# A change to a kernel

A Trainium2 kernel in Tile. Each change is traced through the code before it is run; then its result is given, and at the end why.

## The inputs

From the reference program:

~~~python
D_MODEL = 1024
BATCH = 1
SEQ = 256
DEPTH = 1
CHUNK = 64
Q_BLOCK = 128
EPS = 1e-6
DA_HEADS = 8
DA_HEAD_DIM = 64
DA_WIDTH = DA_HEADS * 2 * DA_HEAD_DIM
ROPE_THETA = 10000.0
ML_HEADS = 4
ML_WIDTH = D_MODEL
ML_HEAD_DIM = ML_WIDTH // ML_HEADS
CONV_WIDTH = 4
D_FF = 2816
FFN_RES = 0.5
N_MOD = 9
DEPTH_2 = 2
N_A_LAYERS = DEPTH_2 // 2
N_B_LAYERS = DEPTH_2 - N_A_LAYERS
A_HEADS = 8
A_HEAD_DIM = 128
A_WIDTH = A_HEADS * A_HEAD_DIM
A_CONV = 4
A_CHUNK = 64
B_HEADS = 16
B_GROUPS = 2
B_HPG = B_HEADS // B_GROUPS
B_HEAD_DIM = 64
B_WIDTH = B_HEADS * B_HEAD_DIM
N_BRANCH = 3
L_CMP = 32
CMP_STRIDE = 16
CMP_HIDDEN = 256
L_SLC = 64
N_SEL = 16
WINDOW = 512
Q_BLOCK_2 = 64
NUM_BUCKETS = 32
MAX_DISTANCE = 128
NEG_INF = -1e30
SEL_BOOST = 1e9
_drawn_inputs = setup_inputs
def setup_inputs(seed=0):
    out = dict(first_inputs(seed))
    for name, value in second_inputs(seed + 1).items():
        if name != "x":
            out[name + "_2"] = value
    return out
def setup_inputs(seed=0):
    import zlib
    import numpy as np
    out = dict(_drawn_inputs(seed))
    spreads = {}
    factors = {'lambda_q1': 8.0,
     'lambda_q2': 2.896,
     'g_subln': 4.116,
     'conv_b': 7.572,
     'ml_skip': 7.213,
     'g_mlnorm': 6.043,
     'g_ff2': 2.91,
     'rel_bias_2': 5.956,
     'ada_b_2': 3.386,
     'norm_g_2': 8.0,
     'a_onorm_g_2': 8.0,
     'kv_norm_g_2': 8.0,
     'cmp_pos_k_2': 8.0,
     'cmp_pos_v_2': 8.0,
     'cmp_k_w1_2': 4.665,
     'cmp_k_w2_2': 4.783,
     'final_g_2': 2.9}
    for name, (base, spread) in spreads.items():
        noise = np.random.default_rng([zlib.crc32(name.encode()), seed]).standard_normal(out[name].shape)
        drawn = base * np.exp(spread * noise) if base else spread * noise
        out[name] = __import__('jax').numpy.asarray(drawn.astype(out[name].dtype))
    for name, factor in factors.items():
        out[name] = (out[name] * factor).astype(out[name].dtype)
    return out
~~~

## The kernel

This version passes the check below. Parts that the changes do not touch are left out, as marked.

~~~python
import math
from contextlib import ExitStack, contextmanager, nullcontext
import numpy as np
import concourse.bass as bass
import concourse.tile as tile
from concourse import mybir
from concourse._compat import with_exitstack
F32 = mybir.dt.float32
F32R = mybir.dt.float32r
AF = mybir.ActivationFunctionType
OP = mybir.AluOpType
AX = mybir.AxisListType.X
P = 128
T = 256
D = 1024
KD = D // P
FF = 2816
KF = FF // P
NEG = -1e30
# ... lines 20 to 22 left out
def _stream(w):
    w = np.asarray(w)
    k, n = w.shape[0] // P, w.shape[1] // P
    if k == KD:
        t = w.reshape(k, P, n // 2, 2, P).transpose(2, 0, 3, 1, 4)
    else:
        t = w.reshape(k, P, n, P).transpose(2, 0, 1, 3)
    t = t.reshape(n * k, P, P)
    return np.ascontiguousarray(t.reshape(-1, 16, P, P).transpose(0, 2, 1, 3).reshape(-1, P, 16 * P))
def _wide(w, nc_, kc):
    w = np.asarray(w)
    k, n = w.shape[0] // P, w.shape[1]
    t = w.reshape(k // kc, kc, P, n // nc_, nc_).transpose(3, 0, 2, 1, 4)
    return np.ascontiguousarray(t.reshape(-1, P, kc * nc_))
# ... lines 37 to 48 left out
def _pad(v, at=0):
# ... lines 50 to 52 left out
def _constants():
# ... lines 54 to 58 left out
    cos, sin = np.cos(ang).astype(np.float32), np.sin(ang).astype(np.float32)
    c["cos"] = np.tile(cos, (4, 1))
# ... lines 61 to 65 left out
        same = (i[:, None] // (2 * b) == i[None, :] // (2 * b))
# ... lines 67 to 69 left out
    c["id16"] = np.tile(np.eye(16).reshape(1, 256), (P, 1))
    c["sel8"] = i[:, None] % 32 == np.arange(8)[None, :]
# ... lines 72 to 74 left out
    c["cok"] = ok.T.reshape(2, P, 16).transpose(1, 0, 2).reshape(P, 32)
    c["cneg"] = np.where(c["cok"] > 0, 0.0, NEG)
    c["bd"] = 0.5 * (i[:, None] // 16 == np.arange(8)[None, :])
    c["gsel"] = np.concatenate([i[:, None] % 32 == 4 + np.arange(32)[None, :], i[:, None] % 32 == np.arange(4)[None, :]],
# ... lines 79 to 85 stand in the diff
    nf = np.maximum(n, 1).astype(np.float32)
    large = 16 + (np.log(nf / np.float32(16)) / np.float32(math.log(8.0)) * np.float32(16)).astype(np.int32)
    return np.where(n < 16, n, np.minimum(large, 31))
def _bias_constants():
    d = 255 - np.arange(384)
    hot = (_bucket(d)[None, :] == np.arange(32)[:, None]) & (d >= 0)
    neg = np.where(d < 0, -NEG, 0.0)
    dc = np.arange(T)[None, :] - (16 * np.arange(15)[:, None] + 31)
    hc = (_bucket(dc)[None] == np.arange(32)[:, None, None]) & (dc >= 0)
    hcp = np.zeros((4, 32, 4, T), np.float32)
    for j in range(15):
# ... lines 97 to 103 stand in the diff
for _n, _w in CST_SPEC:
    CST[_n] = (_o, _w)
    _o += _w
NCST = _o
ADA_ORDER = [2, 4, 3, 5, 7, 6, 8, 10, 9, 11, 13, 12, 14]
def pack(inp):
    g = {k: np.asarray(v) for k, v in inp.items()}
    a = {}
    a["xT"] = np.ascontiguousarray(g["x"][0].T.reshape(KD, P, T).transpose(1, 0, 2))
    def col(*ws):
        return np.concatenate(ws, 1)
    for s in "12":
        wg = g[f"w{s}_gate"][0].reshape(D, KF, P)
        wu = g[f"w{s}_up"][0].reshape(D, KF, P)
# ... lines 118 to 130 left out
    wif = g["w_if"][0].reshape(3 * KD, P, 8)
# ... lines 132 to 141 left out
    a["wba"] = np.ascontiguousarray(ba.reshape(KD, P, P).transpose(1, 0, 2).reshape(1, P, KD * P))
    q, k, v = (aw[:, 1024 * i:1024 * i + 1024].reshape(D, 8, P) for i in range(3))
# ... lines 144 to 147 left out
    a["wqkv"] = _stream(np.concatenate(order, 1))
    a["wz"] = _stream(aw[:, 3072:4096])
    a["wao"] = _stream(g["a_out_w_2"][0])
    kv = g["kv_w_2"].reshape(D, 6, 2, 64)
    a["wkvk"] = _stream(np.concatenate([kv[:, 0].reshape(D, P), kv[:, 1].reshape(D, P), kv[:, 2, 0], kv[:, 4, 0],
                                        kv[:, 2, 1], kv[:, 4, 1]], 1))
# ... lines 154 to 160 stand in the diff
        a["cw1" + n] = np.ascontiguousarray(g[f"cmp_{n}_w1_2"].reshape(2, 8, P, 256).transpose(0, 2, 1, 3)
                                            .reshape(2, P, 2048))
    a["cw2"] = np.ascontiguousarray(np.stack([g["cmp_k_w2_2"], g["cmp_v_w2_2"]]).reshape(2, 2, P, 64)
                                    .transpose(2, 0, 1, 3))
# ... lines 165 to 167 left out
    a["rel"] = rel.reshape(P, 64)
    a["wada"] = np.ascontiguousarray(g["w_ada"][0].T.reshape(72, P, D))
    a["wada2"] = np.ascontiguousarray(g["ada_w_2"].transpose(0, 2, 1).reshape(48, P, D))
    a["cs"] = np.ascontiguousarray(np.concatenate([g["c"], g["c_2"]], 0))
# ... lines 172 to 191 left out
def tile_kernel(ctx: ExitStack, tc: tile.TileContext, a, stages=ALL, dbg=None):
# ... lines 193 to 195 left out
    wp = ctx.enter_context(tc.tile_pool(name="weights", bufs=2))
# ... lines 197 to 201 left out
    def big(sp, name, dt=F32, n=KD, w=T, tag=None):
        return sp.tile([P, n, w], dt, name=name, tag=tag or name)
# ... lines 204 to 207 left out
    def bank(name, ring, shape=(P, 512)):
        i = turn[ring] = turn.get(ring, -1) + 1
        b = rings[ring][i % len(rings[ring])]
        return pp.tile(list(shape), F32, name=name, tag=f"b{b}", bufs=1)
    def mmbank(name="mm", tag="mm"):
        return bank(name, tag, (P, 2, T))
    def pbank(name, tag, bufs, shape=(P, 512)):
        return bank(name, tag, shape)
# ... lines 216 to 222 left out
    last = {}
# ... lines 224 to 228 left out
    def C(n):
        o, w = CST[n]
        t, o0 = next((t_, l_) for l_, r_, t_ in reversed(held) if l_ <= o < r_)
        return t[:, o - o0:o - o0 + w]
# ... lines 233 to 252 left out
    RAW = 5
# ... lines 254 to 260 left out
    def ada_row():
        t = ap.tile([P, D], F32, name="crow")
        src = a["cs"][len(csrc):len(csrc) + 1]
        nc.sync.dma_start(t, bass.AP(tensor=src.tensor, offset=src.offset, ap=[[0, P], [1, D]]))
        csrc.append(t)
    def first_row():
        nc.scalar.activation(epsc, epsc, AF.Silu)
        nc.vector.memset(epsc, EPS)
        c1 = wp.tile([1, D], F32, name="c1", tag="raw", bufs=RAW)
# ... lines 270 to 272 left out
        ps = [bank("pc1", "ot") for _ in range(2)]
# ... lines 274 to 303 left out
        bias = lambda k, w: V("ada_b_2", i // 8 * 8 - 72 + k, w) if l else V("b_ada", i // 8 * 8 + k, w)
# ... lines 305 to 342 left out
    def wblock(src, half=None, behind=()):
# ... lines 344 to 367 left out
        last["PE"] = nc.tensor.matmul(out, wl[:, o:o + P], xh[k], start=False, stop=stop, skip_group_check=True)
    def gemm(src, nblk, x, consumer, kt=KD, tag="mm", order=None, alone=None):
        if kt == KD:
            order = order or list(range(KD))
            for b in range(nblk):
                wb = wblock(src[b])
                if alone and b == nblk - 1:
                    for n in range(2):
                        ps = mmbank(tag=tag)
                        for k in order:
                            mm3(ps[:, 0], wb[k // 4], (2 * (k % 4) + n) * P, x, k, k == order[0], k == order[-1])
                        alone(2 * b + n, ps[:, 0])
                    return
                ps = mmbank(tag=tag)
                for k in order:
                    for n in range(2):
                        mm3(ps[:, n], wb[k // 4], (2 * (k % 4) + n) * P, x, k, k == order[0] and n == 0, k == order[-1])
                consumer(2 * b, ps)
            return
        ps = None
        blk = None
        for t in range(nblk * 16):
            if t % 16 == 0:
                blk = wblock(src[t // 16])
            n, k = divmod(t, kt)
            by_one = alone and n >= nblk * 16 // kt - 2
            if k == 0 and (n % 2 == 0 or by_one):
                ps = mmbank()
            mm3(ps[:, 0 if by_one else n % 2], blk[t % 16 // 8], t % 8 * P, x, k, k == 0, k == kt - 1)
            if k == kt - 1 and by_one:
                alone(n, ps[:, 0])
            elif k == kt - 1 and n % 2 == 1:
                consumer(n - 1, ps)
    def gemm_x(src, nblk, x, consumer):
        xh, xl = x
        for j in range(nblk // 2):
            ps = [mmbank().rearrange("p a b -> p (a b)") for _ in range(2)]
            for b in range(2):
                for hf, (wh, wl) in enumerate(wblock(src[2 * j + b])):
                    for kk in range(2):
                        k = 4 * b + 2 * hf + kk
                        for i, (x_, w_) in enumerate(((xh, wh), (xh, wl), (xl, wh))):
                            for t in range(2):
                                nc.tensor.matmul(ps[t], x_[k][:, t * P:(t + 1) * P], w_[:, kk * 512:(kk + 1) * 512],
                                                 start=(k == 0 and i == 0), stop=(k == KD - 1 and i == 2),
                                                 skip_group_check=True)
            for t in range(2):
                consumer(j, t, ps[t])
# ... lines 416 to 421 left out
    def bcast_cols(ps, r, idx, dst0=0):
        for j, c_ in enumerate(idx):
# ... lines 424 to 444 left out
        ps = pbank("pss", "ss", 1)
# ... lines 446 to 448 left out
    def open_norm(weights=None, ring="ss"):
# ... lines 450 to 466 left out
        def close(ready=None):
            ps = pbank("pss", ring, 1)
            cols = [(n * t + j, t, j) for j in reversed(range(n)) for t in range(2)]
            for x, lastly in ((acc, False), ([acc[n]] * n, True)):
                for o, t, j in cols:
                    nc.tensor.matmul(ps[:, o:o + 1], x[j][:, t * P:(t + 1) * P],
                                     weights(KD - 1) if lastly and j else ones[:, 0:1],
                                     start=not lastly and o == cols[0][0], stop=lastly and o == cols[-1][0],
                                     skip_group_check=True)
# ... lines 476 to 483 left out
    def norm_parts(hh, rb, A, S, name="u", pool=None):
# ... lines 485 to 519 left out
    def after(*engines):
        with ExitStack() as st_:
            for e in engines:
                if e in last:
                    st_.enter_context(tc.issue_after(last[e].ins))
            yield
# ... lines 526 to 528 left out
    def ffn(st, gu, dn, A, S, G, extra=None, head=None, weights=None, silu=None):
        ada_rate[0] = 1.0 if head is not None else 1.4
        sp = st.enter_context(tc.tile_pool(name="ffn", bufs=1))
        rb, _ = rms() if head is None else first_norm(sp, silu)
# ... lines 533 to 577 left out
        gemm(dn, 11, (ghk, glk), kt=KF, **resid(G))
    def mix(st):
        sp = st.enter_context(tc.tile_pool(name="mix", bufs=1))
        wk = st.enter_context(tc.tile_pool(name="mixw", bufs=1))
        rb, _ = rms()
        u = norm_u(h, rb, lambda k: dv("A2", k), lambda k: mod(3, k))
        constants(sp, "cos", "mneg")
        with after("u7D", "u7A"):
# ... lines 586 to 589 left out
            lc = sp.tile([P, 8], F32, name="lc")
            for j in range(2):
                nc.vector.scalar_tensor_tensor(lt, lam4[:, 2 * j], 1.0, lam4[:, 2 * j + 1], op0=OP.mult, op1=OP.mult,
                                               accum_out=lc[:, j:j + 1])
# ... lines 594 to 602 stand in the diff
        nc.sync.dma_start(wif, a["wif"])
        xmh = big(sp, "xmh", F32R)
        xml = big(sp, "xml", F32R)
# ... lines 606 to 608 left out
        def cons_xm(n, ps):
            s2 = slice(n, n + 2)
            nc.scalar.copy(xmh[:, s2], ps)
            nc.vector.tensor_sub(xml[:, s2], ps, xmh[:, s2].bitcast(F32))
            for j in range(2):
                i = n + j
                cv = small("cv", pool=wk, bufs=3, tag="t1")
                nc.scalar.activation(cv, ps[:, j], AF.Identity, bias=V("conv_b", i), scale=V("conv_w", 24 + i))
# ... lines 617 to 622 left out
        qr = [sp.tile([P, T], F32, name=f"qr{i}", tag=f"ya{i}") for i in range(8)]
        kr = [sp.tile([P, T], F32, name=f"kr{i}", tag=f"yb{i}") for i in range(8)]
        def cons_rope(n, ps, dst, scale):
            raw = wk.tile([P, 2, T], F32, name="rraw", bufs=4, tag="t2a")
            nc.scalar.activation(raw, ps, AF.Copy, scale=scale)
            sw = wk.tile([P, 2, T], F32, name="rsw", bufs=3, tag="t2b")
            for b in range(4):
                o = 32 * (b ^ 1)
                nc.scalar.dma_start(sw[32 * b:32 * b + 32], raw[o:o + 32])
            nc.vector.tensor_mul(raw, raw, C("cos")[:, None, :].to_broadcast([P, 2, T]))
            nc.vector.tensor_mul(sw, sw, C("sin")[:, None, :].to_broadcast([P, 2, T]))
            for j in range(2):
                nc.vector.tensor_add(dst[n + j], raw[:, j], sw[:, j])
        ada_rate[0] = 0.2
# ... lines 637 to 643 stand in the diff
        ml = {}
        for typ, nm, tag in ((2, "v", "xm"), (0, "q", "xmh"), (1, "k", "xml")):
            x_ = (tiles(xmh), tiles(xml)) if nm == "v" else (tiles(xch), tiles(xcl))
# ... lines 647 to 649 left out
            for hd in range(4):
                ps = mmbank()
                for k in range(2):
                    for n in range(2):
                        mm3(ps[:, n], w[hd // 2], (hd % 2 * 4 + k * 2 + n) * P, x_, 2 * hd + k, k == 0 and n == 0,
                            k == 1)
                nc.scalar.copy(d_[:, 2 * hd:2 * hd + 2], ps)
        gpp = pbank("gpp", "sc", 2)
# ... lines 658 to 665 left out
        nc.tensor.matmul(gpr[:36, :T], C("gsel"), gpart, start=True, stop=True)
# ... lines 667 to 671 left out
        nc.scalar.activation(r2, r2, AF.Exp, scale=-1.0)
        nc.scalar.activation(r2, r2, AF.Ln, bias=1.0)
# ... lines 674 to 678 left out
        nc.scalar.activation(r2, r2, AF.Exp, scale=-1.0)
# ... lines 680 to 690 left out
        for hd in range(4):
# ... lines 692 to 704 left out
        for hd in range(4):
            pb = pbank("mpb", "ot", 2)
            nc.tensor.matmul(pb[:, :T], C("ident")[0:4, hd:hd + 1].to_broadcast([4, P]), r0, start=True, stop=True)
            w = small("mw", w=384, pool=wk, bufs=4, tag="t2a")
            nc.vector.scalar_tensor_tensor(w[:, 0:T], pb[:, 0:T], mcol[:, hd:hd + 1], C("mneg"), op0=OP.add,
                                           op1=OP.min)
            nc.vector.scalar_tensor_tensor(w[:, T:], pb[:, P:T], mcol[:, 4 + hd:5 + hd], C("mneg")[:, :P], op0=OP.add,
                                           op1=OP.min)
            nc.scalar.activation(w, w, AF.Exp)
            qk = pbank("mqk", "sc", 2)
# ... lines 715 to 731 left out
        for hd in range(4):
            w = ws[hd]
            num = pbank("mnum", "sc", 2, (P, 2, T))
            for e in range(2):
                c0 = hd * T + e * P
                nc.tensor.matmul(num[:, e], vt[:, 0, c0:c0 + P], w[:, 0:T], start=True, stop=False,
                                 skip_group_check=True)
                nc.tensor.matmul(num[:, e, P:], vt[:, 1, c0:c0 + P], w[:, T:], start=False, stop=True,
                                 skip_group_check=True)
            nc.scalar.copy(hcell[:, 2 * hd:2 * hd + 2], num)
# ... lines 742 to 744 left out
            for t in range(2):
                colsum(12 + 4 * t + hd, sq[:, t * P:(t + 1) * P])
        nc.vector.scalar_tensor_tensor(dr, stat[:, 12:20], 1.0 / T, de, op0=OP.mult, op1=OP.add)
# ... lines 748 to 787 stand in the diff
            nc.tensor.matmul(po[:, P:T], va[:, 1, hd * P:(hd + 1) * P], at[:, T:], start=False, stop=True,
                             skip_group_check=True)
            o = sp.tile([P, T], F32, name=f"o32_{hd}", tag=f"ya{hd}")
            nc.scalar.copy(o, po[:, :T])
            sq = small("dsq", pool=wk, bufs=3, tag="t1")
# ... lines 793 to 795 left out
            o32.append(o)
# ... lines 797 to 799 left out
        def gate(d_, i, b):
            gemm(a["wgo"][4 * i + b:4 * i + b + 1], 1, u,
# ... lines 802 to 819 left out
        for hd in range(8):
# ... lines 821 to 825 left out
        for b in range(4):
# ... lines 827 to 832 left out
            for hd in (2 * b, 2 * b + 1):
# ... lines 834 to 837 left out
                yh = sp.tile([P, T], F32R, name=f"yah{hd}", tag=f"yb{hd}")
# ... lines 839 to 865 left out
    def delta(st, fin):
        sp = st.enter_context(tc.tile_pool(name="delta", bufs=1))
        wk = st.enter_context(tc.tile_pool(name="deltaw", bufs=1))
        dp = st.enter_context(tc.tile_pool(name="deltad", bufs=1, space=bass.MemoryType.DRAM))
        NB = 2
        constants(sp, "mneg", "sel8")
        ident = C("ident")
# ... lines 873 to 875 left out
        else:
            rb, _ = rms()
# ... lines 878 to 882 left out
        def cons_qkv(n, ps):
            hd = n // 2
            if hd < 8:
                src = (hd, 8 + hd)
                dst = [q8[:, hd], k8[:, hd]]
            else:
                src = (n, n + 1)
# ... lines 890 to 898 left out
            th = wk.tile([P, 2, T], F32, name="th", bufs=2)
# ... lines 900 to 912 left out
        ps = mmbank()
# ... lines 914 to 982 left out
        def prep(hd):
            q_, k_ = q8[:, hd], k8[:, hd]
# ... lines 985 to 988 left out
            X = wk.tile([P, T], F32, name="X", bufs=2)
# ... lines 990 to 1001 left out
            m_ = sp.tile([P, 2, 2, P], F32, name=f"MA{hd}")
# ... lines 1003 to 1064 left out
        zs = big(sp, "zs")
# ... lines 1066 to 1069 left out
        TU = [wk.tile([P, 2, 2, P], F32, name=f"TU{i}") for i in range(8)]
        for g in range(2):
            hs = range(4 * g, 4 * g + 4)
            if g == 1:
# ... lines 1074 to 1083 left out
                gemm(a["wz"][3:4], 1, u, lambda n, ps: nc.scalar.copy(zs[:, 6 + n:8 + n], ps), tag="ot")
            for hd in hs:
                for c_ in range(2):
                    nc.vector.tensor_mul(TU[hd][:, c_].rearrange("p t (a b) -> p t a b", a=8),
                                         TC[:, :, 8 * g + 4 * c_ + hd % 4, None, :].to_broadcast([P, 2, 8, 16]),
                                         bd16[:, None].to_broadcast([P, 2, 8, 16]))
            for lev in (16, 32):
                for hd in hs:
                    tu = TU[hd]
                    pP = pbank("pP", "sc", 2, (P, 2, P))
                    for c_ in range(2):
                        nc.tensor.matmul(pP[:, c_], MA[hd][:, c_, 0], tu[:, c_, 0], start=True, stop=True)
                    Pm = wk.tile([P, 2, P], F32, name="Pm", bufs=NB)
                    nc.vector.tensor_mul(Pm, pP, C(f"lo{lev}")[:, None, :].to_broadcast([P, 2, P]))
                    pT = pbank("pT", "ot", 2, (P, 2, 2, P))
                    for c_ in range(2):
                        nc.tensor.matmul(pT[:, c_, 0], tu[:, c_, 1], Pm[:, c_], start=True, stop=True)
                        nc.tensor.matmul(pT[:, c_, 1], Pm[:, c_], tu[:, c_, 1], start=True, stop=True)
                    last["tu"] = nc.vector.tensor_sub(tu, tu, pT)
            lo, hi = slice(0, 64), slice(64, P)
            for hd in hs:
                tu = TU[hd]
                pP = pbank("pP", "sc", 2, (P, 2, 64))
                for c_ in range(2):
                    nc.tensor.matmul(pP[hi, c_], MA[hd][lo, c_, 0, hi], tu[lo, c_, 0, lo], start=True, stop=True)
                Pm = wk.tile([P, 2, P], F32, name="Pm", bufs=NB)
                nc.scalar.copy(Pm[hi, :, lo], pP[hi])
                pT = pbank("pT", "ot", 2, (P, 2, 64))
                for c_ in range(2):
                    nc.tensor.matmul(pT[lo, c_], Pm[hi, c_, lo], tu[hi, c_, 1, hi], start=True, stop=True)
                nc.scalar.activation(tu[lo, :, 1, hi], pT[lo], AF.Copy, scale=-1.0)
        vn2 = sp.tile([P, 2, 8, P], F32, name="vn2", tag="q8")
        S1 = [wk.tile([P, 4, P], F32, name="S1", tag="cv", bufs=2) for _ in range(2)]
        def step(left, right, put):
            for g in range(2):
                pn = pbank("pn", "sc", 2, (P, 4, P))
# ... lines 1120 to 1136 left out
        for hd in range(8):
# ... lines 1138 to 1154 left out
        yh, yl = [], []
        for hd in range(8):
# ... lines 1157 to 1169 left out
    dq = ctx.enter_context(tc.tile_pool(name="bias", bufs=1, space=bass.MemoryType.DRAM))
    dTB = dq.tile([16, 16, 384], F32, name="dTB")
    dCB = dq.tile([P, 512], F32, name="dCB")
    def biases(sp):
# ... lines 1174 to 1201 left out
        nc.vector.tensor_scalar(gw[:, 8:16], gw[:, 8:16], EPS, None, op0=OP.add)
# ... lines 1203 to 1205 left out
    def nsa(st):
        sp = st.enter_context(tc.tile_pool(name="nsa", bufs=1))
        wk = st.enter_context(tc.tile_pool(name="nsaw", bufs=1))
        ident = C("ident")
        constants(sp, "cok", "sel30")
        rb, _ = rms([("sq",), ("rmsA", "rmsD"), ("s3A", "s3D"), ("s7A", "s7D")])
        su = norm_u(h, rb, lambda k: V("kv_norm_g_2", k), None, name="s", pool=sp)
        u = norm_u(h, rb, lambda k: dv("A5", k), lambda k: mod(12, k))
# ... lines 1214 to 1220 stand in the diff
                nc.scalar.copy(tmp, ps)
                for g in range(2):
# ... lines 1223 to 1229 stand in the diff
        for hf, (wh, wl) in enumerate(wblock(a["wkvv"][0])):
            for kc in range(4):
                k = 4 * hf + kc
                for i, (x_, w_) in enumerate(((su[0], wh), (su[0], wl), (su[1], wh))):
                    for t in range(2):
                        nc.tensor.matmul(pv[t][:, 0], x_[k][:, t * P:(t + 1) * P], w_[:, kc * T:(kc + 1) * T],
                                         start=(k == 0 and i == 0), stop=(k == KD - 1 and i == 2),
# ... lines 1237 to 1250 stand in the diff
        VB = [sp.tile([P, 8, 64], F32, name=f"VB{g}") for g in range(2)]
# ... lines 1252 to 1258 stand in the diff
                src = bass.AP(tensor=base.tensor, offset=base.offset, ap=[list(base.ap[0]), [2, 16], [16, 15]])
                nc.vector.tensor_add(bl[:, :, 15 * g:15 * g + 15], src,
                                     V("pos_" + "kv"[typ], 0, 16)[:, :, None].to_broadcast([P, 16, 15]))
            bls.append(bl)
        hids = []
        phb = {}
        def compress(typ, half):
            if not half:
                phb[typ] = bank("ph", "ot", (P, T))
            ph = phb[typ]
            for b in (2 * half, 2 * half + 1):
                raw = wp.tile([P, 8 * P], F32, name="raw", tag="raw", bufs=RAW)
                nc.sync.dma_start(raw, a["cw1" + "kv"[typ]][b // 2][:, b % 2 * 8 * P:(b % 2 + 1) * 8 * P])
                for j in range(4):
                    nc.tensor.matmul(ph[32 * j:32 * j + 32], bls[typ][:, 4 * b + j], raw[:, j * T:(j + 1) * T],
# ... lines 1274 to 1280 stand in the diff
                nc.tensor.matmul(pt[:, ht], phs[:, ht * P:(ht + 1) * P], C("sel30"), start=True, stop=True)
            hid = wk.tile([P, 2, 30], F32, name="chid", bufs=2)
            nc.scalar.activation(hid, pt, AF.Tanh, scale=0.5)
            nc.vector.scalar_tensor_tensor(hid, hid, 1.0, pt, op0=OP.add, op1=OP.mult)
            hids.append(hid)
        def expand(typ):
            hid = hids[typ]
            if typ == 0:
                p2 = bank("p2", "sc")
                for o in (0, 64):
                    for ht in range(2):
                        nc.tensor.matmul(p2[o:o + 64, :30], cw2[:, 0, ht], hid[:, ht], start=(ht == 0), stop=(ht == 1))
                    nc.scalar.activation(kc[o:o + 64, :, o // 64, :15],
# ... lines 1294 to 1301 left out
            for g in range(2):
# ... lines 1303 to 1306 left out
                nc.vector.tensor_mul(VB[g], p2[:, None, :64].to_broadcast([P, 8, 64]),
                                     C("bd")[:, :, None].to_broadcast([P, 8, 64]))
        def queries(b):
            gemm(a["wbq"][b:b + 1], 1, u, lambda n, ps: cons_q(2 * b, ps))
        gcol = sp.tile([P, 2, 48], F32, name="gcol")
        rawg = wk.tile([P, KD * 48], F32, name="rawg", tag="w2", bufs=3)
# ... lines 1313 to 1315 left out
        nc.scalar.copy(gh.rearrange("p a b -> p (a b)"), rawg)
        nc.vector.tensor_sub(gl.rearrange("p a b -> p (a b)"), rawg, gh.bitcast(F32).rearrange("p a b -> p (a b)"))
        def gates():
            pg = bank("pg", "sc")
            for k in range(KD):
# ... lines 1321 to 1342 stand in the diff
            if i == 2:
                expand(0)
        gates()
        expand(1)
        nc.scalar.dma_start(CB.rearrange("p a b c -> p (a b c)"), dCB)
        d2a = dTB[0, 0, 0:1]
# ... lines 1349 to 1361 stand in the diff
            nc.vector.tensor_reduce(cs[:, 0], L, AX, OP.max)
            nc.vector.tensor_sub(L, L, b3(cs[:, 0], 16))
            nc.scalar.activation(L, L, AF.Exp)
            nc.vector.tensor_mul(L, L, C("cok")[:, None, 16 * t:16 * t + 16].to_broadcast([P, 16, 16]))
            nc.vector.tensor_reduce(cs[:, 1], L, AX, OP.add)
            nc.vector.tensor_scalar(cs[:, 1], cs[:, 1], 1e-30, None, op0=OP.max)
            nc.vector.reciprocal(cs[:, 2], cs[:, 1])
# ... lines 1369 to 1407 stand in the diff
                pw[b] = mmbank()
            w = wblock(a["wbo"][b], half)[0]
            for k in range(4 * half, 4 * half + 4):
                for n in range(2):
# ... lines 1412 to 1470 stand in the diff
        show("x3", h)
        rb, _ = rms()
        for k in range(KD):
# ... lines 1474 to 1481 left out
    nc.vector.scalar_tensor_tensor(gb, V("b_ada", 8, 8), 1.0, V("g_ff1", 0, 8), op0=OP.add, op1=OP.mult)
    constants(cp, "ident", "ident")
# ... lines 1484 to 1527 left out
~~~

## The check

Each version is built for the chip and then run in the instruction-level simulator with its race detector on. The run must end, and the outputs must be finite and agree with the reference within bounds. A version can fail by a data race, a semaphore race, a deadlock, NaN or inf, wrong values, a read of memory that it has not written, or a refusal by the build. The simulator fills memory that was never written with NaN and refuses most reads of bytes that still belong to an earlier tile. Tile gives a tile its slot at its first write; tiles of one tag take their slots in the order in which the code first writes them, while other ready work may be reordered; a deadlock over slots is found when the kernel is built. The race detector takes semaphore waits and drains, with what follows from them, as order. Queue order serves between TensorE's matmuls and transposes, except in the row-tile case below; on another engine it does not order a compute instruction's write after an earlier compute instruction's read, whatever the distance. It also counts as data races, when nothing orders them, two engines on one PSUM bank and 32-partition quadrant, reads included; two matmuls from different row tiles of one tiling mode into one bank and quadrant; and two Pool instructions in which different Q7 cores both read or both write the same 16 partitions, the cores being counted from each operand's start partition. A wait on an engine's compute instruction covers its earlier compute instructions. Most reads of SBUF or PSUM bytes last written under another tensor's name are refused, padding included.

## Change 1, to the kernel above

~~~diff
--- before.py
+++ after.py
@@ -79,7 +79,7 @@
                                1) & (i[:, None] % 32 < 8)
     c["gsel"][:, 4:32] = False
     c["sel30"] = i[:, None] % 32 == np.arange(30)[None, :]
-    c["cmb"] = np.concatenate([np.eye(64), np.eye(64)], 0)
+    c["dneg"] = np.where((i[:, None] < 64) & (np.arange(T)[None, :] >= 192), -NEG, 0.0)
     return c
 def _bucket(dist):
     n = np.maximum(dist, 0)
@@ -97,7 +97,7 @@
         hcp[j % 4, :, j // 4] = hc[:, j]
     return (hot.astype(np.float32), np.tile(neg[None], (16, 1)).astype(np.float32),
             hcp.reshape(P, 4 * T), dc)
-CST_SPEC = [("ident", P), ("cos", T), ("sin", T), ("cmb", 64), ("gsel", 36), ("mneg", T), ("lo16", P), ("lo32", P),
+CST_SPEC = [("ident", P), ("cos", T), ("sin", T), ("dneg", T), ("gsel", 36), ("mneg", T), ("lo16", P), ("lo32", P),
             ("bd16", P), ("id16", 256), ("sel8", 8), ("cok", 32), ("cneg", 32), ("bd", 8), ("sel30", 30)]
 CST = {}
 _o = 0
@@ -154,7 +154,8 @@
     a["wkvv"] = _wide(np.concatenate([kv[:, 3].reshape(D, P), kv[:, 5].reshape(D, P)], 1), 256, 8)
     bw = g["b_in_w_2"][0]
     a["wbq"] = _stream(bw[:, :1024])
-    a["wbz"] = _wide(bw[:, 1024:4096], 512, 4)
+    z = bw[:, 1024:4096].reshape(D, 3, 8, P)
+    a["wbz"] = _stream(np.concatenate([z[:, 0], z[:, 1:].transpose(0, 2, 1, 3).reshape(D, 16, P)], 1).reshape(D, -1))
     a["wbg"] = _wide(bw[:, 4096:], 48, 8)
     a["wbo"] = _stream(g["b_out_w_2"][0])
     for n in "kv":
@@ -594,9 +595,6 @@
             nc.scalar.activation(lc[:, 2:4], lc[:, 0:2], AF.Exp)
             nc.vector.tensor_sub(lc[:, 4:5], lc[:, 3:4], lc[:, 2:3])
             nc.vector.tensor_scalar(lc[:, 5:6], lc[:, 4:5], -(0.8 - 0.6 * math.exp(0.0)), None, op0=OP.add)
-            nc.vector.memset(lc[0:64, 5:6], 1.0)
-            cmb = sp.tile([P, 64], F32, name="cmbl")
-            nc.vector.tensor_scalar(cmb, C("cmb"), lc[:, 5:6], None, op0=OP.mult)
             gsub = sp.tile([P, 1], F32, name="gsub")
             nc.vector.tensor_scalar(gsub, V("g_subln"), 1.0 - (0.8 - 0.6 * math.exp(0.0)), None, op0=OP.mult)
         wif = sp.tile([P, 24, 32], F32, name="wif")
@@ -637,7 +635,7 @@
         rings["mm"] = [0, 1, 2, 4, 5, 6, 7]
         for b in range(4):
             gemm(a["wxm"][b:b + 1], 1, u, lambda n, ps: cons_xm(2 * b, ps))
-            gemm(a["wqa"][b:b + 1], 1, u, lambda n, ps: cons_rope(2 * b, ps, qr, 0.125))
+            gemm(a["wqa"][b:b + 1], 1, u, lambda n, ps: cons_rope(2 * b, ps, qr, -0.125))
             gemm(a["wka"][b:b + 1], 1, u, lambda n, ps: cons_rope(2 * b, ps, kr, 1.0))
         ada_rate[0] = 1.5
         rings["mm"] = [0, 1, 2]
@@ -748,40 +746,36 @@
         nc.scalar.activation(dr, dr, AF.Sqrt)
         rm = sp.tile([P, 8], F32, name="rm")
         nc.vector.reciprocal(rm, dr)
-        E2 = sp.tile([P, 2, 4, T], F32, name="E2", tag="wif")
-        E = [E2[:, 0], E2[:, 1]]
-        for e in E:
-            nc.vector.memset(e[:, 0, 64:P], 0.0)
-            nc.vector.memset(e[:, 2, 192:T], 0.0)
+        E2 = sp.tile([P, 2, 2, 384], F32, name="E2", tag="wif")
         o32 = []
         def attend(hd):
-            e = E[hd % 2]
+            e = E2[:, hd % 2]
             st_ = small("dst", w=12, pool=wk)
-            for c0, c1 in ((0, 3), (1, 2)):
+            for i, (t, o, ext) in enumerate(((0, 0, P), (1, P, T))):
                 ps = pbank("dsc", "sc", 2)
-                off = {c0: 0, c1: 64 * (c0 + 1)}
-                for c_ in (c0, c1):
-                    ext = 64 * (c_ + 1)
-                    for m in range(2):
-                        r = slice(64 * m, 64 * m + 64)
-                        nc.tensor.matmul(ps[r, off[c_]:off[c_] + ext], qr[hd][r, 64 * c_:64 * c_ + 64],
-                                         kr[hd][r, :ext], start=True, stop=True)
-                for c_ in (c0, c1):
-                    ext = 64 * (c_ + 1)
-                    nc.vector.tensor_reduce(st_[:, c_:c_ + 1], ps[:, off[c_]:off[c_] + ext], AX, OP.max, negate=True)
-                    nc.scalar.activation(e[:, c_, :ext], ps[:, off[c_]:off[c_] + ext], AF.Exp,
-                                         bias=st_[:, c_:c_ + 1], accum_out=st_[:, 4 + c_:5 + c_])
-            nc.vector.reciprocal(st_[:, 8:12], st_[:, 4:8])
-            cm = wk.tile([P, 4, 64], F32, name="cm", bufs=3, tag="t1")
-            nc.vector.tensor_mul(cm, cmb[:, None, :].to_broadcast([P, 4, 64]),
-                                 st_[:, 8:12][:, :, None].to_broadcast([P, 4, 64]))
+                for m in range(2):
+                    r = slice(64 * m, 64 * m + 64)
+                    nc.tensor.matmul(ps[:, m * ext:(m + 1) * ext], qr[hd][r, t * P:(t + 1) * P], kr[hd][r, :ext],
+                                     start=True, stop=True)
+                for m in range(2):
+                    j = 2 * i + m
+                    x_ = e[:, m, o:o + ext]
+                    nc.vector.tensor_tensor_reduce(x_, ps[:, m * ext:(m + 1) * ext], C("dneg")[:, T - ext:], 1.0, -NEG,
+                                                   OP.add, OP.min, st_[:, j:j + 1])
+                    nc.scalar.activation(x_, x_, AF.Exp, bias=st_[:, j:j + 1], scale=-1.0,
+                                         accum_out=st_[:, 4 + j:5 + j])
+            c_ = st_[:, 8:12]
+            nc.vector.reciprocal(c_, st_[:, 4:8])
+            for i, x_ in enumerate((slice(0, P), slice(P, 384))):
+                nc.vector.tensor_scalar(e[:, 1, x_], e[:, 1, x_], c_[:, 2 * i + 1:2 * i + 2], lc[:, 5:6], op0=OP.mult,
+                                        op1=OP.mult)
+                nc.vector.scalar_tensor_tensor(e[:, 0, x_], e[:, 0, x_], c_[:, 2 * i:2 * i + 1], e[:, 1, x_],
+                                               op0=OP.mult, op1=OP.add)
             pt = pbank("dpt", "ot", 2)
-            for c_ in range(4):
-                nc.tensor.matmul(pt[:, 64 * c_:64 * c_ + 64], e[:, c_, 0:P], cm[:, c_], start=True, stop=True)
-            for c_ in (2, 3):
-                nc.tensor.matmul(pt[:, P + 64 * c_:P + 64 * c_ + 64], e[:, c_, P:], cm[:, c_], start=True, stop=True)
+            for j in range(3):
+                nc.tensor.transpose(pt[:, j * P:(j + 1) * P], e[:, 0, j * P:(j + 1) * P], C("ident"))
             at = small("dat", w=384, pool=wk, bufs=3, tag="t2b")
-            nc.vector.tensor_copy(at, pt[:, :384])
+            nc.scalar.copy(at, pt[:, :384])
             po = pbank("dpo", "ot", 2)
             nc.tensor.matmul(po[:, :T], va[:, 0, hd * P:(hd + 1) * P], at[:, :T], start=True, stop=False,
                              skip_group_check=True)
@@ -1214,7 +1208,8 @@
         CB = sp.tile([P, 2, 16, 16], F32, name="CB")
         TB = sp.tile([P, 16, T], F32, name="TB")
         XK = sp.tile([P, 2, 2, T], F32, name="XK", tag="Y")
-        kk = sp.tile([P, 2, T], F32, name="kk")
+        KH = sp.tile([P, 2, 2, T], F32R, name="KH")
+        KL = sp.tile([P, 2, 2, T], F32R, name="KL")
         def cons_kv(n, ps):
             if n == 0:
                 tmp = wk.tile([P, 2, T], F32, name="ktmp", tag="w2", bufs=3)
@@ -1223,7 +1218,14 @@
                     nc.scalar.dma_start(XK[0:64, :, g], tmp[64 * g:64 * g + 64])
                     nc.scalar.dma_start(XK[64:P, :, g, :T - 1], tmp[64 * g:64 * g + 64, :, 1:])
             else:
-                nc.scalar.copy(kk, ps)
+                for br in range(2):
+                    src = ps[64 * br:64 * br + 64]
+                    own = KH[64 * br:64 * br + 64, :, br]
+                    oth = slice(64 - 64 * br, P - 64 * br)
+                    nc.scalar.copy(own, src)
+                    nc.scalar.copy(KH[oth, :, br], own.bitcast(F32))
+                    nc.vector.tensor_sub(KL[64 * br:64 * br + 64, :, br], src, own.bitcast(F32))
+                    nc.vector.tensor_sub(KL[oth, :, br], src, own.bitcast(F32))
         gemm(a["wkvk"], 2, su, cons_kv)
         vtok = sp.tile([P, 2, T], F32, name="vtok")
         pv = [mmbank() for _ in range(2)]
@@ -1237,14 +1239,15 @@
                                          skip_group_check=True)
         for t in range(2):
             nc.scalar.copy(vtok[:, t], pv[t][:, 0])
-        Q = sp.tile([P, 16, T], F32, name="Q")
-        Qn = [sp.tile([P, 4, T], F32, name=f"Qn{i}", tag=f"z{1 + i}") for i in range(2)]
+        Q = sp.tile([P, 16, T], F32R, name="Q")
+        Qn = sp.tile([P, 8, T], F32, name="Qn")
         def cons_q(n, ps):
-            nc.scalar.activation(Qn[n // 4][:, n % 4:n % 4 + 2], ps, AF.Copy, scale=-0.125)
-            for hh in range(2):
-                for o in range(2):
-                    nc.scalar.activation(Q[64 * o:64 * o + 64, 2 * n + hh:2 * n + hh + 3:2], ps[64 * hh:64 * hh + 64],
-                                         AF.Copy, scale=-0.125)
+            nc.scalar.activation(Qn[:, n:n + 2], ps, AF.Copy, scale=-0.125)
+            for o in range(2):
+                r, l = slice(64 * o, 64 * o + 64), slice(64 - 64 * o, P - 64 * o)
+                hs = slice(2 * n + o, 2 * n + o + 3, 2)
+                nc.scalar.copy(Q[r, hs], Qn[r, n:n + 2])
+                nc.vector.tensor_sub(Q[l, hs], Qn[r, n:n + 2], Q[r, hs].bitcast(F32))
         cw2 = sp.tile([P, 2, 2, 64], F32, name="cw2")
         nc.sync.dma_start(cw2, a["cw2"])
         kc = sp.tile([P, 2, 2, 16], F32, name="kc")
@@ -1252,7 +1255,7 @@
         nc.vector.memset(kc, 0.0)
         bls = []
         for typ in range(2):
-            bl = wk.tile([P, 16, 32], F32, name="blk", bufs=2)
+            bl = wk.tile([P, 16, 32], F32, name="blk", tag="nL1", bufs=3)
             nc.gpsimd.memset(bl[:, :, 30:], 0.0)
             for g in range(2):
                 base = XK[:, typ, g]
@@ -1274,7 +1277,7 @@
                                      start=(b == 0), stop=(b == 3), skip_group_check=True)
             if not half:
                 return
-            phs = wk.tile([P, T], F32, name="phs", bufs=2)
+            phs = wk.tile([P, T], F32, name="phs", tag="nL0", bufs=3)
             nc.scalar.copy(phs, ph)
             pt = bank("pht", "ot", (P, 2, 30))
             for ht in range(2):
@@ -1321,22 +1324,20 @@
                 for i, (x_, w_) in enumerate(((u[0], gh), (u[0], gl), (u[1], gh))):
                     nc.tensor.matmul(pg[:48, :T], w_[:, k], x_[k], start=(k == 0 and i == 0),
                                      stop=(k == KD - 1 and i == 2), skip_group_check=True)
-            grow = wk.tile([48, T], F32, name="grow")
+            grow = wk.tile([48, T], F32, name="grow", tag="nL0", bufs=3)
             nc.scalar.activation(grow, pg[:48, :T], AF.Tanh, scale=0.5)
             pt = bank("pgt", "sc", (P, 2, 48))
             for t in range(2):
                 nc.tensor.transpose(pt[:, t], grow[:, t * P:(t + 1) * P], ident[0:48, 0:48])
             nc.vector.tensor_scalar(gcol, pt, 0.25, 0.25, op0=OP.mult, op1=OP.add)
-        zs = {}
-        def zpart(br, g):
-            z_ = sp.tile([P, 2, 512], F32, name=f"zs{br}{g}", tag=f"z{(br + 3 * g) % 4}")
-            zs[br, g] = z_
-            def put(j, t, ps):
-                th = wk.tile([P, 512], F32, name="zth", tag="w2", bufs=3)
+        def zpair(b):
+            z_ = wk.tile([P, 2, T], F32, name="zs", bufs=3)
+            def put(n, ps):
+                th = wk.tile([P, 2, T], F32, name="zth", tag="w2", bufs=3)
                 nc.scalar.activation(th, ps, AF.Tanh, scale=0.5)
-                nc.vector.scalar_tensor_tensor(z_[:, t], th, 1.0, ps, op0=OP.add, op1=OP.mult)
-            b = 4 * br + 2 * g
-            gemm_x(a["wbz"][b:b + 2], 2, u, put)
+                nc.vector.scalar_tensor_tensor(z_, th, 1.0, ps, op0=OP.add, op1=OP.mult)
+            gemm(a["wbz"][b:b + 1], 1, u, put)
+            return z_
         for i in range(4):
             queries(i)
             compress(i // 2, i % 2)
@@ -1349,13 +1350,13 @@
         for i in range(8):
             nc.scalar.dma_start(TB[16 * i:16 * i + 16], bass.AP(tensor=d2a.tensor, offset=d2a.offset + 127 - 16 * i,
                                                                 ap=[[383, 16], [16 * 384, 16], [1, T]]))
-        Y = sp.tile([P, 2, 2, 512], F32, name="Y")
+        Y = sp.tile([P, 8, T], F32, name="Y")
         b3 = lambda x, n: x[:, :, None].to_broadcast([P, x.shape[1], n])
         Ls = []
         for t in range(2):
             pc = bank("pcs", "sc", (P, 16, 16))
             for i in range(8):
-                nc.tensor.matmul(pc[:, 2 * i:2 * i + 2], Qn[i // 4][:, i % 4, t * P:(t + 1) * P], kc[:, i // 4], start=True, stop=True)
+                nc.tensor.matmul(pc[:, 2 * i:2 * i + 2], Qn[:, i, t * P:(t + 1) * P], kc[:, i // 4], start=True, stop=True)
             L = wk.tile([P, 16, 16], F32, name="cL", bufs=2)
             cs = wk.tile([P, 4, 16], F32, name="cs", bufs=2)
             nc.vector.tensor_sub(L, CB[:, t], pc)
@@ -1369,39 +1370,29 @@
             nc.vector.tensor_mul(cs[:, 3], cs[:, 2], gcol[:, t, 0:16])
             nc.vector.tensor_mul(L, L, b3(cs[:, 3], 16))
             Ls.append(L)
-        zpart(0, 0)
-        EcT = []
+        z0 = [zpair(0)]
+        EcT = wk.tile([P, 2, T], F32, name="EcT")
         for t in range(2):
             pt = bank("pct", "sc")
             for g in range(2):
                 nc.tensor.transpose(pt[:, g * P:(g + 1) * P], Ls[t][:, 8 * g:8 * g + 8].rearrange("p a b -> p (a b)"),
                                     ident)
-            e = wk.tile([P, 2, P], F32, name="EcT", bufs=2)
-            nc.scalar.copy(e, pt[:, :T].rearrange("p (a b) -> p a b", a=2))
-            EcT.append(e)
-        zpart(0, 1)
-        for g in range(2):
-            for t in range(2):
-                pc = bank("poc", "ot")
-                nc.tensor.matmul(pc, EcT[t][:, g], VB[g].rearrange("p a b -> p (a b)"), start=True, stop=True)
-                nc.vector.tensor_mul(Y[:, t, g], pc, zs[0, g][:, t])
-        zpart(1, 0)
+            nc.scalar.copy(EcT[:, :, t * P:(t + 1) * P], pt[:, :T].rearrange("p (a b) -> p a b", a=2))
+        for b in range(4):
+            if b:
+                z0.append(zpair(b))
+            pc = bank("poc", "ot", (P, 2, T))
+            for i in range(2):
+                p = 2 * b + i
+                nc.tensor.matmul(pc[:, i], VB[p // 4][:, 2 * (p % 4):2 * (p % 4) + 2].rearrange("p a b -> p (a b)"),
+                                 EcT[:, p // 4], start=True, stop=True)
+            nc.vector.tensor_mul(Y[:, 2 * b:2 * b + 2], pc, z0[b])
         rings["mm"] = [0, 1]
         rings["qk"] = [2, 3]
         rings["pt"] = [4, 5]
         rings["av"] = [6, 7]
-        mn = sp.tile([P, 4, 2, 8], F32, name="mn")
-        co = sp.tile([P, 4, 2, 8], F32, name="co")
         yh = big(sp, "nyh", F32R, tag="sh")
         yl = big(sp, "nyl", F32R, tag="sl")
-        def features(g):
-            for n in (4 * g, 4 * g + 2):
-                pt = bank("nyt", "pt", (P, 2, T))
-                for j in range(2):
-                    for t in range(2):
-                        nc.tensor.transpose(pt[:, j, t * P:(t + 1) * P], Y[:, t, g, (n - 4 * g + j) * P:(n - 4 * g + j + 1) * P], ident)
-                nc.scalar.copy(yh[:, n:n + 2], pt)
-                nc.vector.tensor_sub(yl[:, n:n + 2], pt, yh[:, n:n + 2].bitcast(F32))
         pw = {}
         def outputs(b, half):
             if half == 0:
@@ -1412,59 +1403,61 @@
                     mm3(pw[b][:, n], w, (2 * (k % 4) + n) * P, (tiles(yh), tiles(yl)), k, k == 0 and n == 0, k == KD - 1)
             if half:
                 resid(lambda k: mod(14, k))["consumer"](2 * b, pw[b])
-        for p_, (g, br) in enumerate(((0, 0), (0, 1), (1, 0), (1, 1))):
-            r = slice(64 * br, 64 * br + 64)
-            vc = slice(P * br + 64 * g, P * br + 64 * g + 64)
-            O = [bank("av", "av", (P, 8, 64)) for _ in range(2)]
-            for i in range(8):
-                hd = 8 * g + i
-                ps = bank("qk", "qk", (P, 384))
-                L = wk.tile([P, 384], F32, name="nL", bufs=3)
-                for t, o, ext in ((1, 0, T), (0, T, P)):
-                    q_ = nc.tensor.matmul(ps[:, o:o + ext], Q[r, hd, t * P:(t + 1) * P], kk[r, g, :ext], start=True,
-                                          stop=True)
-                    if i == 0:
-                        last["qk"] = q_
-                for t, o, ext in ((1, 0, T), (0, T, P)):
-                    m_ = mn[:, p_, t, i:i + 1]
-                    nc.vector.tensor_tensor_reduce(L[:, o:o + ext], ps[:, o:o + ext], TB[:, hd, T - ext:], 1.0, -NEG,
-                                                   OP.add, OP.min, m_)
-                    nc.scalar.activation(L[:, o:o + ext], L[:, o:o + ext], AF.Exp, bias=m_, scale=-1.0,
-                                         accum_out=co[:, p_, t, i:i + 1])
+        def maps(hd):
+            g = hd // 8
+            ps = [bank("qk", "qk", (P, 2, n)) for n in (T, P)]
+            for p_, t, ext in ((0, 1, T), (1, 0, P)):
+                for j, k_ in enumerate((KH, KL)):
+                    last["qk"] = nc.tensor.matmul(ps[p_], Q[:, hd, t * P:(t + 1) * P], k_[:, g, :, :ext], start=j == 0,
+                                                  stop=j == 1)
+            L1 = wk.tile([P, 2, T], F32, name="nL1", bufs=3)
+            L0 = wk.tile([P, 2, P], F32, name="nL0", bufs=3)
+            st_ = wk.tile([P, 12], F32, name="nst", bufs=4)
+            for p_, L, ext in ((0, L1, T), (1, L0, P)):
+                for br in range(2):
+                    i = 2 * p_ + br
+                    m_ = st_[:, i:i + 1]
+                    nc.vector.tensor_tensor_reduce(L[:, br], ps[p_][:, br], TB[:, hd, T - ext:], 1.0, -NEG, OP.add, OP.min, m_)
+                    nc.scalar.activation(L[:, br], L[:, br], AF.Exp, bias=m_, scale=-1.0, accum_out=st_[:, 4 + i:5 + i])
+            c_ = st_[:, 8:12]
+            nc.vector.tensor_scalar(c_, st_[:, 4:8], 1e-30, None, op0=OP.max)
+            nc.vector.reciprocal(c_, c_)
+            for p_, L in ((0, L1), (1, L0)):
+                for br in range(2):
+                    gate = gcol[:, 1 - p_, 16 + 16 * br + hd:17 + 16 * br + hd]
+                    nc.vector.tensor_scalar(L[:, br], L[:, br], c_[:, 2 * p_ + br:2 * p_ + br + 1], gate, op0=OP.mult, op1=OP.mult)
+            out = []
+            for br in range(2):
                 pt = bank("pt", "pt", (P, 384))
-                for j in range(3):
-                    nc.tensor.transpose(pt[:, j * P:(j + 1) * P], L[:, j * P:(j + 1) * P], ident)
-                ET = wk.tile([P, 384], F32, name="nET", bufs=3)
-                if i % 2:
-                    nc.scalar.copy(ET, pt)
-                else:
-                    nc.vector.tensor_copy(ET, pt)
-                nc.tensor.matmul(O[1][:, i], ET[:, 0:P], vtok[:, 0, vc], start=True, stop=False, skip_group_check=True)
-                nc.tensor.matmul(O[1][:, i], ET[:, P:T], vtok[:, 1, vc], start=False, stop=True, skip_group_check=True)
-                nc.tensor.matmul(O[0][:, i], ET[:, T:], vtok[:, 0, vc], start=True, stop=True)
-            c_ = co[:, p_]
-            nc.vector.tensor_scalar(c_, c_, 1e-30, None, op0=OP.max)
-            nc.vector.reciprocal(c_, c_)
-            o = 16 + 16 * br + 8 * g
-            nc.vector.tensor_mul(c_, c_, gcol[:, :, o:o + 8])
-            for t in range(2):
-                y = wk.tile([P, 8, 64], F32, name="ny", tag="w2", bufs=3)
-                nc.vector.tensor_mul(y, O[t], b3(c_[:, t], 64))
-                yf = y.rearrange("p a b -> p (a b)")
-                nc.vector.tensor_mul(yf, yf, zs[1 + br, g][:, t])
-                nc.vector.tensor_add(Y[:, t, g], Y[:, t, g], yf)
-            with after("qk"):
-                if p_ < 3:
-                    zpart(*((2, 0), (1, 1), (2, 1))[p_])
-                if p_ == 1:
-                    features(0)
-                if p_ == 3:
-                    outputs(0, 0)
-                    outputs(1, 0)
+                for j, src in enumerate((L0[:, br], L1[:, br, :P], L1[:, br, P:])):
+                    nc.tensor.transpose(pt[:, j * P:(j + 1) * P], src, ident)
+                ET = wk.tile([P, 384], F32, name="nET", bufs=5)
+                nc.scalar.copy(ET, pt)
+                out.append(ET)
+            return out
+        for p in range(8):
+            g = p // 4
+            z_ = zpair(4 + p)
+            ET = [maps(2 * p + i) for i in range(2)]
+            av = bank("av", "av", (P, 2, T))
+            for br in range(2):
+                vc = slice(P * br + 64 * g, P * br + 64 * g + 64)
+                for kt in range(2):
+                    for i in range(2):
+                        nc.tensor.matmul(av[64 * i:64 * i + 64, br, P * kt:], vtok[:, kt, vc],
+                                         ET[i][br][:, T * kt:T + P * kt], start=kt == 0, stop=kt == 1, skip_group_check=True)
+            y = wk.tile([P, 2, T], F32, name="ny", tag="w2", bufs=3)
+            nc.vector.tensor_mul(y, av, z_)
+            nc.vector.tensor_add(y[:, 0], y[:, 0], y[:, 1])
+            nc.vector.tensor_add(Y[:, p], Y[:, p], y[:, 0])
+            nc.scalar.copy(yh[:, p], Y[:, p])
+            nc.vector.tensor_sub(yl[:, p], Y[:, p], yh[:, p].bitcast(F32))
+        with after("qk"):
+            outputs(0, 0)
+            outputs(1, 0)
         rings["mm"] = [2, 3]
         outputs(2, 0)
         outputs(3, 0)
-        features(1)
         open_norm(ring="av")
         for b in range(4):
             outputs(b, 1)
~~~

### Trace

1. The hunks in order.
 - Constants: `cmb` (64 columns) becomes `dneg` (256 columns).
 - `wbz` goes through `_stream`, with branches 1 and 2 interleaved per block.
 - mix: the `cmb` tile and the memset of `lc[0:64, 5:6]` go, and `qr` is scaled by -0.125.
 - `attend`: `E2` is [P,2,2,384] on tag `wif`. Scores go to ring `sc`, transposes to `ot`, and `at` is copied on ScalarE.
 - nsa keys: `KH`/`KL` replace `kk`.
 - nsa queries: `Q` becomes a hi/lo stack and `Qn` one tile.
 - Tags: `blk` moves to `nL1`, `phs` and `grow` to `nL0`.
 - `zpair` replaces `zpart`, `Y` becomes feature-major, and `features` goes.
 - `maps(hd)` and the loop over `p` use rings `qk`, `pt`, `av`.

2. `dneg`: is the mask right for both query tiles? For t=1, ext=256, the slice is `[:, 0:]`. Rows below 64 (tokens 128..191) get 1e30 at keys 192..255. For t=0, ext=128, the slice is `[:, 128:]`, and rows 0..63 get 1e30 at keys 64..127. That is causality by chunks of 64, with the same extents as the old 64, 128, 192, 256. `constants(sp, "cos", "mneg")` runs from cos to mneg, and `dneg` lies between them in `CST_SPEC`. Closed.

3. Signs in `attend`: `qr` carries -0.125, so ps = -s. The reduce writes -s plus the mask and takes the min from 1e30, giving -max s. Exp of -x + m is exp(s - max). Masked entries give exp(-1e30) = 0. Sum slots are 4+j, j = 2i+m. The reciprocal of 4:8 fills 8:12, and c_[2i+1] and c_[2i] match map 1 and map 0. `lc[:, 5]` holds exp(b) - exp(a) - init, the negative lambda, and is now needed on all partitions. The lines that fill `lam4` are left out. The arithmetic closes as far as printed.

4. Score matmuls in `attend`, hd=0, i=0: t=0, ext=128, `ps = pbank("dsc", "sc", 2)`, one bank of [P,512].
 - m=0: r = 0:64, so lhsT is `qr[0][0:64, 0:128]` and rhs is `kr[0][0:64, :128]`. K=64 and M=128. The output is `ps[:, 0:128]`, all four quadrants.
 - m=1: r = 64:128, so lhsT and rhs start at partition 64. The output is `ps[:, 128:256]`, the same bank and all four quadrants.

5. Are these two matmuls in different row tiles? The Trainium skill (TensorE, packing small matmuls) takes the row position from where lhsT and rhs start in SBUF. The first sits at row 0 and the second at row 64, both 64 rows by 128 columns. That is one tiling mode with two row tiles. The removed code wrote `ps[r, ...]`: map 0 to partitions 0..63 and map 1 to 64..127, so its row tiles met disjoint quadrants. The new output has lost that split.

6. Does anything order the pair? They are consecutive on TensorE. No instruction of another engine lies between them, and the readers `tensor_tensor_reduce` come in the next loop. No `after` or critical section stands here. The Trainium skill (PSUM) says that two TensorE writes from different row tiles of one tiling mode into one bank × quadrant raise the collision, and the check counts them as a data race despite queue order. For i=1, ext=256, outputs 0:256 and 256:512 again fill one bank. hd=7 is the same. It therefore happens 16 times, on every schedule, since both writes of a pair always target the same `ps`.

7. Could the build stop earlier here? Partition starts 0 and 64 are legal for operands, and N is 128 or 256 within a 512-column bank. The reduce has one PSUM input and one SBUF input. `E2` needs 6144 bytes against 8192 before, so tag `wif` does not grow. The transposes of `e[:, 0, ...]` have K=128 and write 384 columns. Nothing refuses.

8. nsa keys: block n=2 carries branch br in partitions 64br.. and group in ps[:, g]. `own` is `KH[64br.., :, br]` and the opposite half gets its copy. `KL` is written in both halves, so all [P,2,2,T] are written. `Q[r]` gets hi and `Q[l]` the remainder, for heads 2n+o and 2n+o+2. The product over 128 rows with KH, then KL, gives (hi+lo)(KH+KL). All operands are F32R and one row tile. N is 2·256 = 512, one bank. Closed.

9. av: ET columns are t0/keys 0..127, t1/keys 0..127, t1/keys 128..255. kt=0 takes 0:256 into `av[..., br, 0:]`, and kt=1 takes 256:384 into `128:`. The order br, kt, i finishes branch 0 before branch 1 clears its bits, and i picks distinct quadrants with K=128. Closed.

10. Slots: `nL1` holds two `blk` in three slots and `nL0` takes `phs`, `phs`, `grow`. `nET` has 5 slots with 4 live per pair. `zs` has 3 and each is consumed before the third successor is needed. No cycle shows.

11. nsa space in bytes per partition:
 - KH+KL +8192, kk -2048.
 - z tags -16384, Qn +8192, zs +6144.
 - nL +4608, removed blk, phs and grow -7168.
 - nET +3072, nst +256, mn and co -512.
 
 The net is about +4352. The total cannot be formed from the printed lines, so a refusal remains possible but unshown.

12. Weighing: `attend` puts row tiles 0 and 64 into one bank and the same quadrants back to back, certain on every schedule. The unseen space total is only a possibility. The forecast is a data race at the first pair of score matmuls in `attend(0)`.

Verdict before the run: it fails with a data race (chance of passing: 4 in 100).

### Result

The version failed with a data race.

~~~text
PsumBankConflict: PSUM bank conflict (core 0): PE WRITE(dsc_4055) and the earlier PE WRITE(dsc_4055) both use PSUM bank 6, partitions 0-31, and nothing orders them: the earlier instruction is PE instruction #2510 and engine PE is only synchronized with PE instructions through #2497. PSUM collision: two Tensor Engine matmuls from different row tiles (stationary operands at SBUF partitions 0 and 64, tiling mode 64x128) write the same PSUM bank quadrant (partitions 0-127 and 0-127) without ordering. The PE array runs different row tiles of one tiling mode concurrently; on trn2 this is NRT error 1004 (PSUM_COLLISION) at 4 or more fp32 columns per matmul and silently wrong sums at 1-2 columns.
Prior Instruction I-4056 :  PE Matmult out=[dt.float32@dsc_4055_set:[[512, 128], [1, 128]]] in=[dt.float32@kr0_2568_set:[[256, 64], [1, 128]], dt.float32@qr0_2560_set:[[256, 64], [1, 128]]] start_tensor_calc=True stop_tensor_calc=True tile_size=(64, 128) tile_position=(0, 0) 
Current Instruction I-4057 :  PE Matmult out=[dt.float32@dsc_4055_set+128:[[512, 128], [1, 128]]] in=[dt.float32@kr0_2568_set+16384:[[256, 64], [1, 128]], dt.float32@qr0_2560_set+16384:[[256, 64], [1, 128]]] start_tensor_calc=True stop_tensor_calc=True tile_size=(64, 128) tile_position=(64, 0)  update:S[PE_49]+=2
~~~

## Trying a fix

Steps 4 to 6 found it: I-4056 and I-4057 are the m=0 and m=1 score matmuls at i=0, tile positions (0, 0) and (64, 0), sharing bank 6 of dsc_4055. Each map needs its own bank; ring `sc` already gives two per head.

~~~diff
--- before.py
+++ after.py
@@ -752,14 +752,14 @@
             e = E2[:, hd % 2]
             st_ = small("dst", w=12, pool=wk)
-            for i, (t, o, ext) in enumerate(((0, 0, P), (1, P, T))):
+            for m in range(2):
                 ps = pbank("dsc", "sc", 2)
-                for m in range(2):
-                    r = slice(64 * m, 64 * m + 64)
-                    nc.tensor.matmul(ps[:, m * ext:(m + 1) * ext], qr[hd][r, t * P:(t + 1) * P], kr[hd][r, :ext],
+                r = slice(64 * m, 64 * m + 64)
+                for t, o, ext in ((0, 0, P), (1, P, T)):
+                    nc.tensor.matmul(ps[:, o:o + ext], qr[hd][r, t * P:(t + 1) * P], kr[hd][r, :ext],
                                      start=True, stop=True)
-                for m in range(2):
+                for i, (t, o, ext) in enumerate(((0, 0, P), (1, P, T))):
                     j = 2 * i + m
                     x_ = e[:, m, o:o + ext]
-                    nc.vector.tensor_tensor_reduce(x_, ps[:, m * ext:(m + 1) * ext], C("dneg")[:, T - ext:], 1.0, -NEG,
+                    nc.vector.tensor_tensor_reduce(x_, ps[:, o:o + ext], C("dneg")[:, T - ext:], 1.0, -NEG,
                                                    OP.add, OP.min, st_[:, j:j + 1])
                     nc.scalar.activation(x_, x_, AF.Exp, bias=st_[:, j:j + 1], scale=-1.0,
~~~

Each bank now takes one row tile: 128 + 256 = 384 of 512 columns. A bank passes to another map or head only after its reduces, which wait for the matmuls. The count of two `sc` banks per head is unchanged, SBUF is untouched, and the build had already passed. The remaining risk is a fault in the rewritten nsa part, which the first run may not have reached; its printed matmuls contract over 128 rows, so a pass is likelier than not. Chance of passing: 77 in 100.

The patched version passed the check.

The run confirms the split by map: with one row tile per `ps`, the check passes, in the simulator and not on a chip. The patch cures the fault, writes no explicit wait and keeps the change; it gives up only keeping both maps of one query tile in one bank. That the two `ps` of a head lie in different banks rests on the left-out lines that set `rings`; with a single bank in the ring, the second `ps` would wait for the reduces of the first. "Each map needs its own bank" is too strict, since an order between the two matmuls would also do. One clause of the forecast is too wide: "its printed matmuls contract over 128 rows" leaves out the transposes of `grow`, which contract over 48, from partition 0.

## Why change 1 failed

The deciding rule is in the message and in the Trainium skill (PSUM): different row tiles may not access one bank and quadrant at the same time, and software must keep them apart. Disjoint columns do not help, and neither does queue order. Before the change, `ps[r, off[c_]:...]` put the two row tiles on disjoint quadrants.

A chip would be harmed too: at 128 or 256 columns per matmul, the message gives error 1004.

The trace in hindsight. The forecast was right, and steps 4 to 6, which decided it, hold. The recount agrees: 2 trips times 8 heads is 16 pairs, although the calls of `attend` are left out; `E2` is 6144 bytes against 8192; step 11 nets +4352 bytes. Step 3 rested on the unprinted `lam4` lines and step 11 on an unprinted total. The first run already settled that the failing version builds, so the space doubt is closed for it. Steps 8 to 10 named no second fault. The patched version keeps those printed nsa lines, and its pass supports them in the simulator.

To carry over. When a rewrite moves matmuls of K=64 or less from `ps[r, ...]` to `ps[:, ...]`, check the SBUF start partition of the operands of every matmul into each bank. Different row tiles of one tiling mode, such as starts 0 and 64 here, need an order between them, separate banks or separate quadrants; disjoint columns are not enough.
